# A change to a kernel

A Trainium2 kernel in raw Bass. Each change is traced through the code before it is run; then its result is given, and at the end why.

## The inputs

From the reference program:

~~~python
D_MODEL = 1024
BATCH = 1
SEQ = 512
DEPTH = 2
N_MIXERS = 2
N_HEADS = 8
QK_NOPE_DIM = 128
QK_ROPE_DIM = 64
V_HEAD_DIM = 128
Q_LORA_RANK = 512
KV_LORA_RANK = 256
ROPE_THETA = 10000.0
Q_BLOCK = 128
POOL_WINDOWS = (2, 4, 8, 16)
N_POOL_GROUPS = len(POOL_WINDOWS)
POOL_GROUP_DIM = D_MODEL // N_POOL_GROUPS
D_FF_DENSE = 2688
N_EXPERTS = 8
TOP_K = 2
D_FF_EXPERT = 1344
MOE_BLOCK = 256
RMS_EPS = 1e-6
N_MLA_LAYERS = (DEPTH + 1) // 2
N_POOL_LAYERS = DEPTH // 2
kernel_name = "hybrid_mla_pool_moe_decoder"
_drawn_inputs = setup_inputs
def setup_inputs(seed: int = 0) -> dict:
    key = jax.random.key(seed)
    ks = iter(jax.random.split(key, 32))
    def w(shape, fan_in):
        return jax.random.normal(next(ks), shape, jnp.float32) * (fan_in ** -0.5)
    def gain(shape):
        return 1.0 + 0.05 * jax.random.normal(next(ks), shape, jnp.float32)
    LA, LB = N_MLA_LAYERS, N_POOL_LAYERS
    x = jax.random.normal(next(ks), (BATCH, SEQ, D_MODEL), jnp.float32)
    positions = (jnp.arange(SEQ, dtype=jnp.int32)[None, :]
                 + jax.random.randint(next(ks), (BATCH, 1), 0, 1024, dtype=jnp.int32))
    return {
        "x": x,
        "positions": positions,
        "attn_norm": gain((DEPTH, D_MODEL)),
        "ffn_norm": gain((DEPTH, D_MODEL)),
        "mla_w_down": w((LA, D_MODEL, Q_LORA_RANK + KV_LORA_RANK + QK_ROPE_DIM), D_MODEL),
        "mla_q_norm": gain((LA, Q_LORA_RANK)),
        "mla_w_uq": w((LA, Q_LORA_RANK, N_HEADS * (QK_NOPE_DIM + QK_ROPE_DIM)), Q_LORA_RANK),
        "mla_kv_norm": gain((LA, KV_LORA_RANK)),
        "mla_w_ukv": w((LA, KV_LORA_RANK, N_HEADS * (QK_NOPE_DIM + V_HEAD_DIM)), KV_LORA_RANK),
        "mla_w_o": w((LA, N_HEADS * V_HEAD_DIM, D_MODEL), N_HEADS * V_HEAD_DIM),
        "pool_w": w((LB, N_POOL_GROUPS, POOL_GROUP_DIM, POOL_GROUP_DIM), POOL_GROUP_DIM),
        "pool_scale": gain((LB, D_MODEL)),
        "ffn_w_gate": w((LA, D_MODEL, D_FF_DENSE), D_MODEL),
        "ffn_w_up": w((LA, D_MODEL, D_FF_DENSE), D_MODEL),
        "ffn_w_down": w((LA, D_FF_DENSE, D_MODEL), D_FF_DENSE),
        "moe_router": w((LB, D_MODEL, N_EXPERTS), D_MODEL),
        "moe_w_gate": w((LB, N_EXPERTS, D_MODEL, D_FF_EXPERT), D_MODEL),
        "moe_w_up": w((LB, N_EXPERTS, D_MODEL, D_FF_EXPERT), D_MODEL),
        "moe_w_down": w((LB, N_EXPERTS, D_FF_EXPERT, D_MODEL), D_FF_EXPERT),
        "final_norm": gain((D_MODEL,)),
    }
def setup_inputs(seed=0):
    import zlib
    import numpy as np
    out = dict(_drawn_inputs(seed))
    spreads = {}
    factors = {'mla_q_norm': 2.741}
    for name, (base, spread) in spreads.items():
        noise = np.random.default_rng([zlib.crc32(name.encode()), seed]).standard_normal(out[name].shape)
        drawn = base * np.exp(spread * noise) if base else spread * noise
        out[name] = __import__('jax').numpy.asarray(drawn.astype(out[name].dtype))
    for name, factor in factors.items():
        out[name] = (out[name] * factor).astype(out[name].dtype)
    return out
~~~

## The kernel

This version passes the check below. Parts that the changes do not touch are left out, as marked.

~~~python
from contextlib import ExitStack
import concourse.bass as bass
import numpy as np
from concourse import mybir
F32 = mybir.dt.float32
F32R = mybir.dt.float32r
BF16 = mybir.dt.bfloat16
I32 = mybir.dt.int32
ACT = mybir.ActivationFunctionType
ALU = mybir.AluOpType
AX = mybir.AxisListType
P = 128
D = 1024
S = 512
T = S // P
KD = D // P
H = 8
NOPE = 128
ROPE = 64
# ... lines 20 to 25 left out
FG = 3
# ... lines 27 to 29 left out
FEF = FE // P
FTAIL = FE - FEF * P
WINDOWS = (2, 4, 8, 16)
WMAX = max(WINDOWS)
GD = D // len(WINDOWS)
EPS = 1e-6
SCALE = (NOPE + ROPE) ** -0.5
# ... lines 37 to 46 left out
ROUND = 1.5 * 2.0 ** 23
TWO_PI = (6.28125, 0.00193500518798828125, 2 * np.pi - 6.28125 - 0.00193500518798828125)
PI_IN = 3.1415925
UNIT = 1024
SLOTS = 8
STAGES = 8
STAGES_OWN = 6
class plan_weights:
    def __init__(self):
        self.at = {}
        flat = []
        def add(name, slots, stages, twice=()):
# ... lines 59 to 74 left out
        last, uses, seen = {}, [0] * STAGES, {}
# ... lines 76 to 101 left out
def trunk(nc, a, out):
    plan = plan_weights()
    with ExitStack() as ctx:
        def sb(name, shape, dt=F32):
            return ctx.enter_context(nc.sbuf_tensor(name, shape, dt))
        def sem(name):
            return ctx.enter_context(nc.semaphore(name))
        bank = [ctx.enter_context(nc.psum_tensor(f"bank{b}", [P, 512], F32)) for b in range(8)]
        w_hi = sb("w_hi", [P, SLOTS, UNIT], F32R)
        w_lo = sb("w_lo", [P, SLOTS, UNIT], F32R)
# ... lines 112 to 120 left out
        ident = sb("ident", [P, P])
# ... lines 122 to 126 left out
        band = sb("band", [P, 4, P + WMAX])
        band0 = sb("band0", [P, 4, WMAX])
        krT = sb("krT", [P, S])
        qr_now = sb("qr_now", [P, S])
        router = sb("router", [P, KD, E])
# ... lines 132 to 143 left out
        posi = sb("posi", [P, T], I32)
# ... lines 145 to 148 left out
        cqT_hi, cqT_lo = (m[:, 0:4 * S].rearrange("p (k s) -> p k s", k=4) for m in (act_hi_mem, act_lo_mem))
        ckvT_hi, ckvT_lo = (m[:, 4 * S:6 * S].rearrange("p (k s) -> p k s", k=2) for m in (act_hi_mem, act_lo_mem))
        f_hi, f_lo = (m[:, 0:FG * S].rearrange("p (k s) -> p k s", k=FG) for m in (act_hi_mem, act_lo_mem))
        def view(at, n, k=None):
            v = scratch[:, at:at + n]
            return v if k is None else v.rearrange("p (k n) -> p k n", k=k)
        xn = view(0, T * D, T)
# ... lines 156 to 158 left out
        freq = view(5120, ROPE // 2)
        posf = view(5152, T)
        angle, turns, folded, over = (view(5184 + P * n, P, T) for n in range(4))
        trig_arg = view(7808, 384).rearrange("p (a t n) -> p a t n", a=3, t=T)
        gain = view(8192, D)
        qn = view(0, 1024, 2)
# ... lines 165 to 170 stand in the diff
        f_silu = view(4096, 1024, 2)
        f_act = view(5120, 1024, 2)
        xnT = [view(4096 + 1024 * n, 1024, 8) for n in range(2)]
        pscale = view(6144, 1024)
# ... lines 175 to 178 left out
        band_first = view(7168, 4 * (P + WMAX), 4)
# ... lines 180 to 182 left out
        yT = view(6144, KD * C, KD)
        xT = view(6144 + KD * C, KD * C, KD)
# ... lines 185 to 187 left out
        y_in = view(0, 8 * D, 8)
        def stage(s):
            return stage_own[:, s, :] if s < STAGES_OWN else stage_more[:, s - STAGES_OWN, :]
        xbuf = nc.dram_tensor("xbuf", (XROWS, D), F32, kind="Internal").ap()
# ... lines 192 to 197 stand in the diff
        pos_landed = sem("pos_landed")
        router_landed = sem("router_landed")
        pscale_landed = sem("pscale_landed")
# ... lines 201 to 219 left out
        xn_ready = sem("xn_ready")
        dve_step = sem("dve_step")
        trig_ready = sem("trig_ready")
# ... lines 223 to 230 left out
        cT_lo = sem("cT_lo")
# ... lines 232 to 234 left out
        ropeT_done = sem("ropeT_done")
        qr_ready = sem("qr_ready")
# ... lines 237 to 263 left out
        z_done = sem("z_done")
# ... lines 265 to 286 left out
        gains = {"attn0": a["attn_norm"][0:1], "ffn0": a["ffn_norm"][0:1], "attn1": a["attn_norm"][1:2],
# ... lines 288 to 296 left out
        def _(sp):
            def load(name, j, pieces, i=0, job=0):
                back = plan.back(name, j)
                if name in ("step", "tail"):
                    sp.wait_ge(expert_used, plan.unit(name, j, i, job) - (back - 1) + (AHEAD - plan.split))
                elif name == "pre":
                    sp.wait_ge(weight_lo, plan.split)
                elif back is not None:
                    sp.wait_ge(weight_lo, plan.unit(name, j, i, job) - (back - 1))
                s = plan.stage(name, j)
                for dst, src in pieces(stage(s)):
                    sp.dma_start(dst, src).then_inc(landed[s], 16)
            def cols(st, k, n):
                return st[:, 0:k * n].rearrange("p (k n) -> p k n", k=k)
            def x_in(t):
                sp.dma_start(h[:, t, :], a["x"][0, t * P:(t + 1) * P, :]).then_inc(x_landed[t], 16)
# ... lines 313 to 318 stand in the diff
            for k in range(4, 6):
                rows("down", k)
            x_in(2)
# ... lines 322 to 324 left out
            for j in range(2):
                load("rope", j, lambda st: [(st[:, m * 512:m * 512 + 512].rearrange("p (h n) -> p h n", h=H),
                                             w_uq[:, 2 * j + m, :].rearrange("p (h n) -> p h n", h=H)[:, :, NOPE:])
                                            for m in range(2)])
            with sp.Fori(0, H // 2) as pair:
# ... lines 330 to 334 left out
            with sp.Fori(0, FI) as i:
# ... lines 336 to 347 left out
            sp.wait_ge(routed, 1)
            jobs = sp.value_load(table[0:1, 0:1], min_val=E, max_val=JMAX)
            with sp.Fori(0, jobs) as job:
                e = sp.value_load(table[0:1, bass.ds(job + 1, 1)], min_val=0, max_val=E - 1)
                e_next = sp.value_load(table[0:1, bass.ds(job + 2, 1)], min_val=0, max_val=E - 1)
# ... lines 353 to 356 left out
                with sp.Fori(0, (FEF - 2) // 2) as i:
# ... lines 358 to 365 left out
                sp.wait_ge(scattered, 16 * 2 * T)
                sp.wait_ge(xT_done, 1)
# ... lines 368 to 371 left out
            sp.wait_ge(out_stored, 16 * T)
        @block.gpsimd
        def _(pool):
            steps = [0]
            def link(ins):
                steps[0] += 1
                ins.then_inc(pool_step, 1)
                pool.wait_ge(pool_step, steps[0])
            g = nc.gpsimd
            g.memset(eps_t[:, :], EPS).then_inc(eps_ready, 1)
            g.memset(ident[:, :], 0.0)
            link(g.memset(ident_b[:, :], 0.0))
            for m in (ident, ident_b):
# ... lines 385 to 391 stand in the diff
            link(g.memset(before_b[:, :], 1.0))
            g.affine_select(out=causal[:, :], in_=causal[:, :], compare_op=ALU.is_ge, fill=NEG, base=0,
                            pattern=[[-1, P]], channel_multiplier=1)
            g.affine_select(out=before_b[:, :], in_=before_b[:, :], compare_op=ALU.is_ge, fill=0.0, base=-1,
                            pattern=[[1, P]], channel_multiplier=-1).then_inc(consts_ready, 1)
            pool.dma_start(gain_c[:, 0:QR], a["mla_q_norm"].partition_broadcast(P).rearrange("p o d -> p (o d)")
                           ).then_inc(gainc_landed, 16)
            pool.dma_start(gain_c[:, QR:], a["mla_kv_norm"].partition_broadcast(P).rearrange("p o d -> p (o d)")
# ... lines 400 to 406 left out
            for n, w in enumerate(WINDOWS):
                g.memset(band[:, n, :], 1.0 / w)
                g.iota(band0[:, n, :], [[1, WMAX]], base=1, channel_multiplier=0, allow_small_or_imprecise_dtypes=True
# ... lines 410 to 415 left out
            for n, w in enumerate(WINDOWS):
                for m, width in ((band, P + WMAX), (band0, WMAX)):
# ... lines 418 to 421 left out
                link(g.tensor_tensor(band[:, n, 0:P], band[:, n, 0:P], ident[:, :], ALU.subtract))
                link(g.tensor_tensor(band0[:, n, :], band0[:, n, :], ident[:, 0:WMAX], ALU.subtract))
            pool.sem_inc(consts_ready, 1)
            pool.wait_ge(down_freed, KD)
            half = (JMAX + 2) // 2 * C
            for rows in (xbuf[0:half, :], xbuf[half:, :], ybuf[E * C:, :]):
                pool.dma_start(rows.rearrange("(p r) (c n) -> p (r c) n", p=ZP, n=P),
                               zeros[0:ZP, :].unsqueeze(1).broadcast_to([ZP, rows.shape[0] // ZP * (D // P), P])
                               ).then_inc(zero_stored, 16)
            pool.wait_ge(pv_done, H)
            pool.wait_ge(pT_dve, H)
            pool.wait_ge(xn_ready, T)
            g.iota(iota_c, [[1, C]], base=0, channel_multiplier=0, allow_small_or_imprecise_dtypes=True
                   ).then_inc(iotas_ready, 1)
            link(g.tensor_copy(band_first, band[:, :, :]))
            g.tensor_copy(band_first[:, :, 0:WMAX], band0[:, :, :]).then_inc(consts_ready, 1)
            pool.dma_start(gain, gains["ffn0"].partition_broadcast(P).rearrange("p o d -> p (o d)")).then_inc(gain_landed, 16)
            pool.wait_ge(xn_ready, 2 * T)
            pool.dma_start(gain, gains["attn1"].partition_broadcast(P).rearrange("p o d -> p (o d)")).then_inc(gain_landed, 16)
            pool.dma_start(pscale, a["pool_scale"].partition_broadcast(P).rearrange("p o d -> p (o d)")
                           ).then_inc(pscale_landed, 16)
            pool.wait_ge(xn_ready, 3 * T)
            pool.dma_start(gain, gains["ffn1"].partition_broadcast(P).rearrange("p o d -> p (o d)")).then_inc(gain_landed, 16)
            pool.wait_ge(routed, 1)
            pool.wait_ge(zero_stored, 48)
            for c in range(2 * T):
                pool.indirect_dma_start(out=xbuf, out_offset=bass.IndirectOffsetOnAxis(ap=dest[:, c:c + 1], axis=0),
                                        in_=xn[:, c % T, :], in_offset=None).then_inc(scattered, 16)
# ... lines 450 to 470 left out
        def _(act):
            s = nc.scalar
            steps = [0]
            def link(ins):
                steps[0] += 1
                ins.then_inc(act_step, 1)
                act.wait_ge(act_step, steps[0])
            def split(name, j, i=0, job=0, n=UNIT, parts=P):
                st, sl = plan.stage(name, j), plan.slot(name, j)
                act.wait_ge(landed[st], plan.landed(name, j, i, job))
                s.copy(w_hi[0:parts, sl, 0:n], stage(st)[0:parts, 0:n]).then_inc(weight_hi, 1)
            def norm_std(q, t):
                link(s.activation(xn[:, t, :], h[:, t, :], ACT.Square, scale=D ** -0.5, accum_out=sumsq[:, q:q + 1]))
# ... lines 484 to 490 left out
            act.dma_start(posi[:, :], a["positions"].rearrange("o (t p) -> p (o t)", p=P),
                          allow_slow_non_contiguous=True).then_inc(pos_landed, 16)
            act.dma_start(freq, a["rope_freq"].partition_broadcast(P).rearrange("p o d -> p (o d)")
                          ).then_inc(freq_landed, 16)
# ... lines 495 to 499 left out
            def c_std_of(t):
                if t < T - 1:
                    act.wait_ge(c_done, t + 1)
                else:
                    act.wait_ge(down_freed, KD)
                b = 4 + 2 * (t % 2)
                s.activation(cn[:, t % 2, 0:QR], bank[b][:, :], ACT.Square, scale=QR ** -0.5, accum_out=sumsq[:, 16 + t:17 + t])
                link(s.activation(cn[:, t % 2, QR:QR + KVR], bank[b + 1][:, 0:KVR], ACT.Square, scale=KVR ** -0.5,
                                  accum_out=sumsq[:, 20 + t:21 + t]))
                s.activation(rms[:, 16 + t:17 + t], sumsq[:, 16 + t:17 + t], ACT.Sqrt, bias=eps_t[:, 0:1])
                s.activation(rms[:, 20 + t:21 + t], sumsq[:, 20 + t:21 + t], ACT.Sqrt, bias=eps_t[:, 0:1]).then_inc(c_std, 1)
            def c_hi(t):
                act.wait_ge(cT_done, t + 1)
                tok = slice(t * P, (t + 1) * P)
                s.copy(cqT_hi[:, :, tok], bank[2][:, :].rearrange("p (k n) -> p k n", k=4))
                s.copy(ckvT_hi[:, :, tok], bank[3][:, 0:2 * P].rearrange("p (k n) -> p k n", k=2)).then_inc(cT_hi, 1)
# ... lines 516 to 523 left out
            x_std(2)
            x_std(3)
            act.wait_ge(trig_ready, 1)
            s.activation(sin_t[:, :, 32:64], trig_arg[:, 0], ACT.Sin)
# ... lines 528 to 535 stand in the diff
            c_hi(1)
            c_std_of(2)
            for j in range(4):
                act.wait_ge(down_freed, j + 1)
# ... lines 540 to 546 stand in the diff
                s.mul(qn[:, hd, :], bank[4][:, :], SCALE).then_inc(q_ready, 1)
            c_hi(2)
            c_std_of(3)
            qr_out(0)
            c_hi(3)
            qr_out(1)
            q_out(0, 0)
            qr_out(2)
            qr_out(3)
            act.wait_ge(qr_ready, T)
            s.copy(qr_now[:, :], qrT[:, 0, :])
            q_out(0, 1)
            act.wait_ge(k_done, 2)
            for j in range(2):
                split("pair", j, 1)
            def attention(pair, more, between):
# ... lines 563 to 574 left out
                def head_out(hd):
                    act.wait_ge(pv_done, pair * 2 + hd + 1)
                    s.copy(oT_hi[:, bass.ds(pair * 2 + hd, 1), :], bank[3][:, :].unsqueeze(1)).then_inc(o_hi, 1)
# ... lines 578 to 584 left out
                if more:
                    s.copy(qr_now[:, :].unsqueeze(1), qrT[:, bass.ds(pair + 1, 1), :])
# ... lines 587 to 599 left out
            with act.Fori(0, H // 2 - 2) as pair:
                attention(pair, True, next_pair(pair))
            attention(H // 2 - 2, True, lambda place: [split("wo", k) for k in ((0,), (1, 2), (3,), (4, 5))[place]])
            act.wait_ge(k_done, H)
            attention(H // 2 - 1, False, lambda place: [split("wo", k) for k in ((6,), (7,), (), ())[place]])
# ... lines 605 to 642 left out
            for d in range(KD):
                act.wait_ge(z_done, d + 1)
# ... lines 645 to 683 left out
            act.dma_start(gain, gains["final"].partition_broadcast(P).rearrange("p o d -> p (o d)")).then_inc(final_landed, 16)
# ... lines 685 to 696 left out
        def _(pe):
            t_ = nc.tensor
            def mm3(dst, st_hi, st_lo, mv_hi, mv_lo, start, stop, check=False):
                t_.matmul(dst, st_lo, mv_hi, start=start, stop=False, skip_group_check=check)
                t_.matmul(dst, st_hi, mv_lo, start=False, stop=False, skip_group_check=check)
                return t_.matmul(dst, st_hi, mv_hi, start=False, stop=stop, skip_group_check=check)
# ... lines 703 to 705 left out
            def transposes(src, banks):
                for k in range(8):
                    last = t_.transpose(bank[banks[k // 4]][:, k % 4 * P:k % 4 * P + P], src[:, k * P:(k + 1) * P], ident[:, :])
                return last
            def norm_T(q, t, banks=(0, 1)):
                pe.wait_ge(xn_ready, q + 1)
# ... lines 712 to 714 left out
                transposes(xn[:, t, :], banks).then_inc(xnT_done, 1)
            def tok(t):
                return slice(t * P, (t + 1) * P)
            def down(t, between=None):
# ... lines 719 to 722 left out
                def part(k, half):
                    lo, hi = ((0, QR), (QR, DOWN))[half]
                    sl = weights("down", k)
                    return mm3(bank[b + half][:, 0:hi - lo], hnT_hi[:, k, tok(t)], hnT_lo[:, k, tok(t)],
                               w_hi[:, sl, lo:hi], w_lo[:, sl, lo:hi], k == 0, k == KD - 1)
                for k in range(KD):
                    if k == 6 and between:
                        between()
                    for half in range(2):
                        last = part(k, half)
# ... lines 733 to 736 left out
            def latents_T(t):
                pe.wait_ge(c_ready, t + 1)
                if t:
                    pe.wait_ge(cT_lo, t)
                for k in range(7):
                    last = t_.transpose(bank[2 + k // 4][:, k % 4 * P:k % 4 * P + P], cn[:, t % 2, k * P:(k + 1) * P],
                                        ident[:, :])
# ... lines 744 to 747 left out
            down(1, lambda: norm_T(2, 2))
            norm_T(3, 3)
            latents_T(0)
# ... lines 751 to 770 stand in the diff
                return m[:, k, hd, :]
            def wkv(part, k):
                m = (w_hi, w_lo)[part][:, plan.slot("pair", 1), :].rearrange("p (k h n) -> p k h n", k=2, h=2)
                return m[:, k]
            def q_head(pair, hd, first=False):
                if not first:
                    pe.wait_ge(q_ready, 2 * pair + hd)
                weights("pair", 0, pair)
                for k in range(4):
                    last = mm3(bank[4][:, :], wq(0, k, hd), wq(1, k, hd), cqT_hi[:, k, :], cqT_lo[:, k, :], k == 0, k == 3)
                last.then_inc(q_done, 1)
            def k_head(pair, hd, first=False):
# ... lines 783 to 785 left out
                for k in range(2):
                    last = mm3(bank[5][:, :], wkv(0, k)[:, hd, 0:NOPE], wkv(1, k)[:, hd, 0:NOPE],
                               ckvT_hi[:, k, :], ckvT_lo[:, k, :], k == 0, k == 1)
                last.then_inc(k_done, 1)
            def values(pair, first=False):
# ... lines 791 to 793 left out
                for t in range(T):
                    for k in range(2):
                        last = mm3(bank[6 + t // 2][:, t % 2 * 256:t % 2 * 256 + 256].rearrange("p (h n) -> p h n", h=2),
                                   ckvT_hi[:, k, tok(t)], ckvT_lo[:, k, tok(t)], wkv(0, k)[:, :, NOPE:], wkv(1, k)[:, :, NOPE:],
                                   k == 0, k == 1)
                last.then_inc(v_done, 1)
# ... lines 800 to 817 stand in the diff
                def scores(hd):
                    if hd == 0:
                        pe.wait_ge(q_ready, pair * 2 + 2)
                        pe.wait_ge(k_ready, pair * 2 + 2)
                    r = slice(ROPE * hd, ROPE * hd + ROPE)
                    for qb in range(T):
# ... lines 824 to 826 left out
                        t_.matmul(dst[:, 0:n], qn[:, hd, tok(qb)], kn[:, hd, 0:n], start=True, stop=False)
                        t_.matmul(dst[:, 0:n], qr_now[r, tok(qb)], krT[r, 0:n], start=False, stop=False)
                        t_.matmul(dst[:, tok(qb)], ident_b[:, :], causal[:, :], start=False, stop=True
                                  ).then_inc(scores_done, 1)
                def turn(hd):
                    for qb in range(T):
                        pe.wait_ge(probs_ready, pair * 8 + 4 * hd + qb + 1)
                        at = qb * (qb + 1) // 2 * P
                        for kb in range(qb + 1):
                            col = (qb - kb) * P + (256 if kb == 3 else 0)
                            last = t_.transpose(bank[min(kb, 2)][:, col:col + P],
                                                probs[:, hd, at + kb * P:at + kb * P + P], ident[:, :])
                    last.then_inc(pT_done, 1)
                def head_out(hd):
# ... lines 841 to 843 left out
                    for kb, at in enumerate((0, 512, 896, 1152)):
                        last = t_.matmul(bank[3][:, kb * P:S], v_nat[:, kb, hd * VD:(hd + 1) * VD],
# ... lines 846 to 853 left out
            def next_pair(pair):
                def filler(place):
                    if place == 0:
                        q_head(pair + 1, 0)
                    elif place == 1:
                        k_head(pair + 1, 0)
                    elif place == 2:
                        values(pair + 1)
                        q_head(pair + 1, 1)
# ... lines 863 to 865 left out
            with pe.Fori(0, H // 2 - 1) as pair:
                attention(pair, next_pair(pair))
            def wo_part(t, k):
                sl = weights("wo", k)
                for half in range(2):
                    at = slice(512 * half, 512 * half + 512)
                    last = mm3(bank[4 + 2 * (t % 2) + half][:, :], oT_hi[:, k, tok(t)], oT_lo[:, k, tok(t)],
# ... lines 873 to 877 left out
            def first_heads(place):
                if place == 2:
                    pe.wait_ge(v_ready, H)
# ... lines 881 to 894 left out
            for k in range(H):
# ... lines 896 to 898 left out
            def gate_or_up(i, j, q):
                sl = weights("ffn", 2 * j + q, i)
                for k in range(KD):
                    last = mm3(bank[2 * (j % 2) + q][:, :], w_hi[:, sl, k * P:(k + 1) * P], w_lo[:, sl, k * P:(k + 1) * P],
                               hnT_hi[:, k, :], hnT_lo[:, k, :], k == 0, k == KD - 1)
                return last
            def first_tile():
                for lo, hi in ((0, S - P), (S - P, S)):
                    if lo:
                        pe.wait_ge(xnT_lo, 2 * T)
                    for q in range(2):
                        sl = weights("ffn", q)
# ... lines 911 to 915 left out
                        for k in range(KD):
                            last = mm3(bank[q][:, lo:hi], w_hi[:, sl, k * P:(k + 1) * P], w_lo[:, sl, k * P:(k + 1) * P],
                                       hnT_hi[:, k, lo:hi], hnT_lo[:, k, lo:hi], k == 0 and lo == 0, k == KD - 1 and hi == S,
                                       check=True)
                return last
            def ffn(i, first=False):
# ... lines 922 to 930 left out
                sl = [weights("ffn", 2 * FG + j, i) for j in range(FG)]
                pe.wait_ge(act_lo, i * FG + 2)
                for half in range(2):
                    at = slice(512 * half, 512 * half + 512)
                    for j in range(FG):
                        if j == 2 and half == 0:
                            pe.wait_ge(act_lo, i * FG + 3)
                        for t in range(T):
# ... lines 939 to 942 left out
                            last = mm3(bank[4 + t][:, :], f_hi[:, j, tok(t)], f_lo[:, j, tok(t)],
                                       w_hi[:, sl[j], at], w_lo[:, sl[j], at], j == 0, j == FG - 1)
                            if j == FG - 1:
                                last.then_inc(ffn_done, 1)
            ffn(0, first=True)
# ... lines 948 to 962 stand in the diff
                    sl = weights("pool", g // 2)
                    for k in range(2):
                        at = ((g % 2) * 2 + k) * GD
                        last = mm3(bank[mix_bank[t] + g // 2][:, g % 2 * GD:g % 2 * GD + GD],
                                   zT_hi[:, 2 * g + k, tok(t)], zT_lo[:, 2 * g + k, tok(t)],
                                   w_hi[:, sl, at:at + GD], w_lo[:, sl, at:at + GD], k == 0, k == 1)
                if groups[-1] == 3:
                    last.then_inc(mix_done, 1)
            def rows_T(t):
                pe.wait_ge(xn_ready, 3 * T + t + 1)
                pe.wait_ge(xnT_hi, 2 * T + t)
                pe.wait_ge(xnT_lo, 2 * T + t)
                transposes(xn[:, t, :], (6, 7)).then_inc(xnT_done, 1)
            def logits(t):
                pe.wait_ge(xnT_hi, 2 * T + t + 1)
                pe.wait_ge(xnT_lo, 2 * T + t + 1)
                for k in range(KD):
                    last = t_.matmul(bank[2][0:E, tok(t)], router[:, k, :], xnT[t % 2][:, k, :], start=k == 0, stop=k == KD - 1)
# ... lines 981 to 986 left out
            pe.wait_ge(z_lo, KD)
# ... lines 988 to 999 left out
            for t in range(T):
                last = t_.transpose(bank[2][:, t * E:(t + 1) * E], logitsT[:, tok(t)], ident[0:E, 0:E])
            last.then_inc(logits_done, 1)
            pe.wait_ge(chosen, 1)
            for t in range(T):
                for c in range(t + 1):
                    last = t_.matmul(bank[5][:, t * E:(t + 1) * E], (before_b if c == t else ones_b)[:, :], picked[:, c, :],
                                     start=c == 0, stop=c == t)
            for c in range(T):
                last = t_.matmul(bank[5][:, T * E:(T + 1) * E], ones_b[:, :], picked[:, c, :], start=c == 0, stop=c == T - 1)
            last.then_inc(rank_done, 1)
            x_banks = ((1, 0), (7, 3), (3, 6))
            def first_x():
                pe.wait_ge(sel_ready, 1)
                for k in range(KD):
# ... lines 1015 to 1039 left out
            def down_tile(name, j, par, prod, i=0, job=0, first=False, final=False):
# ... lines 1041 to 1043 left out
                for k in range(KD):
                    col = k % 3 * C
                    last = t_.matmul(bank[4 + k // 3][:, col:col + C], w[0:n, k * P:(k + 1) * P], e_act[0:n, par, :],
                                     start=first and k % 3 == 0, stop=final, skip_group_check=True)
# ... lines 1048 to 1056 left out
            with pe.Fori(0, jobs) as job:
                acts = job * MACTS + FT
                turns = (FEF - 2) // 2 - 1
# ... lines 1060 to 1064 left out
                with pe.Fori(0, turns) as i:
# ... lines 1066 to 1069 left out
                down_tile("step", 3, 1, acts + (2 * turns + 2), turns, job)
                gate_up("step", 4, 1, turns, job)
# ... lines 1072 to 1082 left out
                for q in range(2):
                    for k in range(KD):
                        last = t_.transpose(bank[4 + 2 * q + k // 4][0:CH, k % 4 * P:k % 4 * P + P], yT[:, k, q * CH:(q + 1) * CH],
                                            ident[:, :])
                last.then_inc(y_nat_done, 1)
        @block.vector
        def _(dve):
            v = nc.vector
            steps = [0]
            def link(ins):
                steps[0] += 1
                ins.then_inc(dve_step, 1)
                dve.wait_ge(dve_step, steps[0])
            def split(name, j, i=0, job=0, n=UNIT, parts=P):
                st, sl = plan.stage(name, j), plan.slot(name, j)
                dve.wait_ge(weight_hi, plan.unit(name, j, i, job) + 1)
                v.tensor_tensor(w_lo[0:parts, sl, 0:n], stage(st)[0:parts, 0:n], w_hi[0:parts, sl, 0:n],
                                ALU.subtract).then_inc(weight_lo, 1)
            def norm_rows(q, t):
# ... lines 1102 to 1108 stand in the diff
                dve.wait_ge(xnT_hi, q + 1)
                for b in range(2):
                    at = (slice(None), slice(4 * b, 4 * b + 4), slice(t * P, (t + 1) * P))
                    last = v.tensor_tensor(hnT_lo[at], bank[banks[b]][:, :].rearrange("p (k n) -> p k n", k=4), hnT_hi[at],
                                           ALU.subtract)
                last.then_inc(xnT_lo, 1)
            def rotate(out_, tmp, q, heads, t):
                n = len(range(*t.indices(T)))
                shape = [P, n, heads, ROPE]
                half = [P, n, heads, ROPE // 2]
                v.tensor_tensor(out_, q, cos_t[:, t, :].unsqueeze(2).broadcast_to(shape), ALU.mult)
                v.tensor_tensor(tmp[..., 0:32], q[..., 32:64], sin_t[:, t, 0:32].unsqueeze(2).broadcast_to(half), ALU.mult)
                link(v.tensor_tensor(tmp[..., 32:64], q[..., 0:32], sin_t[:, t, 32:64].unsqueeze(2).broadcast_to(half),
                                     ALU.mult))
                return v.tensor_tensor(out_, out_, tmp, ALU.add)
            def latents(t):
                dve.wait_ge(c_std, t + 1)
                v.reciprocal(rms[:, 16 + t:17 + t], rms[:, 16 + t:17 + t])
                link(v.reciprocal(rms[:, 20 + t:21 + t], rms[:, 20 + t:21 + t]))
                b = 4 + 2 * (t % 2)
                c = cn[:, t % 2, :]
                v.scalar_tensor_tensor(c[:, 0:QR], bank[b][:, :], rms[:, 16 + t:17 + t], gain_c[:, 0:QR], ALU.mult, ALU.mult)
                v.scalar_tensor_tensor(c[:, QR:QR + KVR], bank[b + 1][:, 0:KVR], rms[:, 20 + t:21 + t], gain_c[:, QR:],
                                       ALU.mult, ALU.mult)
                kr = c[:, QR + KVR:DOWN]
                link(rotate(kr.unsqueeze(1).unsqueeze(1), krope_tmp[:, 0, :].unsqueeze(1).unsqueeze(1),
                            bank[b + 1][:, KVR:KVR + ROPE].unsqueeze(1).unsqueeze(1), 1, slice(t, t + 1)))
                v.tensor_copy(c[:, DOWN:DOWN + ROPE], kr).then_inc(c_ready, 1)
            def latents_lo(t):
                dve.wait_ge(cT_hi, t + 1)
                tok = slice(t * P, (t + 1) * P)
                v.tensor_tensor(cqT_lo[:, :, tok], bank[2][:, :].rearrange("p (k n) -> p k n", k=4), cqT_hi[:, :, tok],
                                ALU.subtract)
# ... lines 1142 to 1148 stand in the diff
            norm_rows(1, 1)
            for k in range(4, 8):
                split("down", k, n=DOWN)
# ... lines 1152 to 1178 stand in the diff
            latents_lo(1)
            latents(2)
            for j in range(4):
# ... lines 1182 to 1189 stand in the diff
                v.tensor_copy(kn[:, hd, :], bank[5][:, :]).then_inc(k_ready, 1)
            def v_out(hd):
                for b in range(2):
                    last = v.tensor_copy(v_nat[:, 2 * b:2 * b + 2, hd * VD:(hd + 1) * VD],
# ... lines 1194 to 1197 left out
            latents(3)
# ... lines 1199 to 1203 left out
            dve.wait_ge(ropeT_done, T)
# ... lines 1205 to 1211 left out
            def attention(pair, more, between):
                def softmax(hd):
# ... lines 1214 to 1218 left out
                    def divide(qb):
# ... lines 1220 to 1224 left out
                        v.tensor_scalar(probs[:, hd, at:at + n], probs[:, hd, at:at + n], row_inv[:, col:col + 1], None,
                                        ALU.mult).then_inc(probs_ready, 1)
# ... lines 1227 to 1235 left out
                def head_out(hd):
                    dve.wait_ge(o_hi, pair * 2 + hd + 1)
                    at = bass.ds(pair * 2 + hd, 1)
                    v.tensor_tensor(oT_lo[:, at, :], bank[3][:, :].unsqueeze(1), oT_hi[:, at, :],
                                    ALU.subtract).then_inc(o_lo, 1)
# ... lines 1241 to 1265 left out
            def add_attention(t):
                if t < T - 1:
                    dve.wait_ge(wo_done, t + 1)
                else:
                    dve.wait_ge(wo_freed, H)
# ... lines 1271 to 1286 left out
            def ffn_act(i, j):
# ... lines 1288 to 1292 left out
                v.tensor_tensor(f_lo[:, j, :], f_act[:, j % 2, :], f_hi[:, j, :], ALU.subtract).then_inc(act_lo, 1)
            def pool_scale():
                dve.wait_ge(pscale_landed, 16)
                for j in range(2):
# ... lines 1297 to 1299 left out
                    v.tensor_tensor(w, w, scale.unsqueeze(2).broadcast_to([P, 2, 2, GD]), ALU.mult).then_inc(pool_scaled, 1)
            def ffn(i, following, scaling=None):
# ... lines 1302 to 1308 left out
                for half in range(2):
                    following(half)
                    at = slice(512 * half, 512 * half + 512)
                    for t in range(T):
                        dve.wait_ge(ffn_done, i * 8 + 4 * half + t + 1)
                        v.tensor_tensor(h[:, t, at], bank[4 + t][:, :], h[:, t, at], ALU.add).then_inc(h_ffn, 1)
# ... lines 1315 to 1319 left out
            for d in range(KD):
                dve.wait_ge(z_hi, d + 1)
                v.tensor_tensor(zT_lo[:, d, :], bank[d][:, :], zT_hi[:, d, :], ALU.subtract).then_inc(z_lo, 1)
# ... lines 1323 to 1374 left out
            v.tensor_tensor(picked[:, :, :], first, second, ALU.add).then_inc(chosen, 1)
# ... lines 1376 to 1459 left out
~~~

## The check

Each version is built for the chip and then run in the instruction-level simulator with its race detector on. The run must end, and the outputs must be finite and agree with the reference within bounds. A version can fail by a data race, a semaphore race, a deadlock, NaN or inf, wrong values, a read of memory that it has not written, or a refusal by the build. The simulator fills memory that was never written with NaN and refuses most reads of bytes that still belong to an earlier tile. The race detector takes semaphore waits and drains, with what follows from them, as order. Queue order serves between TensorE's matmuls and transposes, except in the row-tile case below; on another engine it does not order a compute instruction's write after an earlier compute instruction's read, whatever the distance. It also counts as data races, when nothing orders them, two engines on one PSUM bank and 32-partition quadrant, reads included; two matmuls from different row tiles of one tiling mode into one bank and quadrant; and two Pool instructions in which different Q7 cores both read or both write the same 16 partitions, the cores being counted from each operand's start partition. A wait on an engine's compute instruction covers its earlier compute instructions. Most reads of SBUF or PSUM bytes last written under another tensor's name are refused, padding included.

## Change 1, to the kernel above

~~~diff
--- before.py
+++ after.py
@@ -165,6 +165,7 @@
         kn = view(1024, 1024, 2)
         v_nat = view(2048, 1024, T)
         qrT = view(3072, 2048, H // 2)
+        rope_bank = (0, 1, 4, 0)
         rotated, rope_tmp = ([view(1024 + (t % 2) * 1024 + 512 * n, 512) for t in range(T)] for n in range(2))
         probs = view(5120, 2560, 2)
         probsT = view(7680, 1280)
@@ -192,6 +193,7 @@
         ybuf = nc.dram_tensor("ybuf", (JMAX * C, D), F32, kind="Internal").ap()
         landed = [sem(f"landed{s}") for s in range(STAGES)]
         x_landed = [sem(f"x_landed{t}") for t in range(T)]
+        attn_gain_landed = sem("attn_gain_landed")
         gain_landed = sem("gain_landed")
         gainc_landed = sem("gainc_landed")
         freq_landed = sem("freq_landed")
@@ -313,6 +315,7 @@
             def rows(name, k):
                 load(name, k, lambda st: [(st[:, 0:rows_of[name].shape[1]], rows_of[name][k * P:(k + 1) * P, :])])
             x_in(0)
+            sp.dma_start(gain, gains["attn0"].partition_broadcast(P).rearrange("p o d -> p (o d)")).then_inc(attn_gain_landed, 16)
             for k in range(4):
                 rows("down", k)
             x_in(1)
@@ -385,7 +388,6 @@
                 last = g.affine_select(out=m[:, :], in_=m[:, :], compare_op=ALU.not_equal, fill=1.0, base=0,
                                        pattern=[[-1, P]], channel_multiplier=1)
             last.then_inc(consts_ready, 1)
-            pool.dma_start(gain, gains["attn0"].partition_broadcast(P).rearrange("p o d -> p (o d)")).then_inc(gain_landed, 16)
             g.memset(causal[:, :], 0.0)
             g.memset(zeros[:, :], 0.0)
             g.memset(ones_b[:, :], 1.0)
@@ -528,8 +530,8 @@
             s.activation(cos_t[:, :, 0:32], trig_arg[:, 1], ACT.Sin)
             s.activation(cos_t[:, :, 32:64], trig_arg[:, 1], ACT.Sin)
             s.activation(sin_t[:, :, 0:32], trig_arg[:, 2], ACT.Sin).then_inc(trig_done, 1)
+            c_std_of(0)
             norm_hi(2, 2)
-            c_std_of(0)
             norm_hi(3, 3)
             c_hi(0)
             c_std_of(1)
@@ -540,7 +542,7 @@
                 split(("rope", "pair")[j // 2], j % 2)
             def qr_out(t):
                 act.wait_ge(ropeT_done, t + 1)
-                s.mul(qrT[:, :, t * P:(t + 1) * P], bank[t % 2][:, :].rearrange("p (k n) -> p k n", k=4), SCALE
+                s.mul(qrT[:, :, t * P:(t + 1) * P], bank[rope_bank[t]][:, :].rearrange("p (k n) -> p k n", k=4), SCALE
                       ).then_inc(qr_ready, 1)
             def q_out(pair, hd):
                 act.wait_ge(q_done, 2 * pair + (hd + 1))
@@ -751,20 +753,19 @@
             down(2)
             latents_T(1)
             def rope_q(t):
-                if t < 2:
-                    pe.wait_ge(cT_lo, t + 1)
-                else:
-                    pe.wait_ge(qr_ready, t - 1)
+                pe.wait_ge(cT_lo, t + 1)
+                if t == 3:
+                    pe.wait_ge(qr_ready, 1)
                 for k in range(4):
                     sl = weights("rope", k // 2)
                     at = slice(k % 2 * 512, k % 2 * 512 + 512)
-                    last = mm3(bank[t % 2][:, :], cqT_hi[:, k, tok(t)], cqT_lo[:, k, tok(t)], w_hi[:, sl, at], w_lo[:, sl, at],
+                    last = mm3(bank[rope_bank[t]][:, :], cqT_hi[:, k, tok(t)], cqT_lo[:, k, tok(t)], w_hi[:, sl, at], w_lo[:, sl, at],
                                k == 0, k == 3)
                 last.then_inc(rope_done, 1)
             def rope_T(t):
                 pe.wait_ge(rope_ready, t + 1)
                 for k in range(4):
-                    last = t_.transpose(bank[t % 2][:, tok(k)], rotated[t][:, tok(k)], ident[:, :])
+                    last = t_.transpose(bank[rope_bank[t]][:, tok(k)], rotated[t][:, tok(k)], ident[:, :])
                 last.then_inc(ropeT_done, 1)
             def wq(part, k, hd):
                 m = (w_hi, w_lo)[part][:, plan.slot("pair", 0), :].rearrange("p (k h n) -> p k h n", k=4, h=2)
@@ -800,18 +801,17 @@
             down(3, lambda: rope_q(0))
             latents_T(2)
             rope_q(1)
+            rope_q(2)
             rope_T(0)
             latents_T(3)
-            pe.wait_ge(cT_lo, 3)
-            rope_q(2)
             rope_T(1)
-            pe.wait_ge(cT_lo, T)
-            q_head(0, 0, True)
             rope_q(3)
             rope_T(2)
+            pe.wait_ge(qr_ready, 3)
+            q_head(0, 0, True)
             k_head(0, 0, True)
+            rope_T(3)
             values(0, True)
-            rope_T(3)
             q_head(0, 1)
             k_head(0, 1)
             def attention(pair, filler):
@@ -948,15 +948,15 @@
             with pe.Fori(0, FI - 1) as i:
                 ffn(i + 1)
             pe.wait_ge(consts_ready, 4)
-            for t in range(T):
-                pe.wait_ge(xn_ready, 2 * T + t + 1)
-                for d in range(KD):
-                    n = P + WMAX if t < T - 1 else P
-                    bands = (band_first if t == 0 else band)[:, d // 2, 0:n]
-                    last = t_.matmul(bank[d][:, t * P:t * P + n], xn[:, t, d * P:(d + 1) * P], bands,
-                                     start=t == 0, stop=t == T - 1, skip_group_check=True)
-                    if t == T - 1:
-                        last.then_inc(z_done, 1)
+            for t, d in [(t, d) for t in range(2) for d in range(KD)] + [(t, d) for d in range(KD) for t in range(2, T)]:
+                if d == 0:
+                    pe.wait_ge(xn_ready, 2 * T + t + 1)
+                n = P + WMAX if t < T - 1 else P
+                bands = (band_first if t == 0 else band)[:, d // 2, 0:n]
+                last = t_.matmul(bank[d][:, t * P:t * P + n], xn[:, t, d * P:(d + 1) * P], bands,
+                                 start=t == 0, stop=t == T - 1, skip_group_check=True)
+                if t == T - 1:
+                    last.then_inc(z_done, 1)
             mix_bank = (0, 2, 4, 0)
             def mix(t, groups):
                 for g in groups:
@@ -1102,7 +1102,10 @@
                 dve.wait_ge(std_ready, q + 1)
                 col = q if q < 4 * T else q - 4 * T
                 link(v.reciprocal(rms[:, col:col + 1], rms[:, col:col + 1]))
-                dve.wait_ge(gain_landed, 16 * (q // T + 1))
+                if q < T:
+                    dve.wait_ge(attn_gain_landed, 16)
+                else:
+                    dve.wait_ge(gain_landed, 16 * (q // T))
                 v.scalar_tensor_tensor(xn[:, t, :], h[:, t, :], rms[:, col:col + 1], gain, ALU.mult, ALU.mult
                                        ).then_inc(xn_ready, 1)
             def norm_lo(q, t, banks=(0, 1)):
@@ -1142,7 +1145,22 @@
                 v.tensor_copy(krT[:, tok], bank[3][:, 2 * P:3 * P])
                 v.tensor_tensor(ckvT_lo[:, :, tok], bank[3][:, 0:2 * P].rearrange("p (k n) -> p k n", k=2),
                                 ckvT_hi[:, :, tok], ALU.subtract).then_inc(cT_lo, 1)
+            dve.wait_ge(pos_landed, 16)
+            dve.wait_ge(freq_landed, 16)
+            link(v.tensor_copy(posf, posi[:, :]))
+            link(v.tensor_tensor(angle, posf.unsqueeze(2).broadcast_to([P, T, 32]),
+                                 freq.unsqueeze(1).broadcast_to([P, T, 32]), ALU.mult))
+            link(v.tensor_scalar(turns, angle, 1 / (2 * np.pi), ROUND, ALU.mult, ALU.add))
+            link(v.tensor_scalar(turns, turns, ROUND, None, ALU.subtract))
             norm_rows(0, 0)
+            for part in TWO_PI:
+                link(v.scalar_tensor_tensor(angle, turns, -part, angle, ALU.mult, ALU.add))
+            link(v.tensor_scalar(over, angle, np.pi / 2, 2 * np.pi, ALU.is_gt, ALU.mult))
+            link(v.scalar_tensor_tensor(folded, angle, np.pi / 2, over, ALU.add, ALU.subtract))
+            v.tensor_scalar(trig_arg[:, 0], angle, PI_IN, -PI_IN, ALU.min, ALU.max)
+            v.tensor_scalar(trig_arg[:, 1], folded, PI_IN, -PI_IN, ALU.min, ALU.max)
+            link(v.tensor_scalar(over, angle, -1.0, None, ALU.mult))
+            v.tensor_scalar(trig_arg[:, 2], over, PI_IN, -PI_IN, ALU.min, ALU.max).then_inc(trig_ready, 1)
             norm_lo(0, 0)
             for k in range(4):
                 split("down", k, n=DOWN)
@@ -1152,27 +1170,12 @@
             norm_lo(1, 1)
             norm_rows(2, 2)
             norm_rows(3, 3)
-            dve.wait_ge(pos_landed, 16)
-            dve.wait_ge(freq_landed, 16)
-            link(v.tensor_copy(posf, posi[:, :]))
-            link(v.tensor_tensor(angle, posf.unsqueeze(2).broadcast_to([P, T, 32]),
-                                 freq.unsqueeze(1).broadcast_to([P, T, 32]), ALU.mult))
-            link(v.tensor_scalar(turns, angle, 1 / (2 * np.pi), ROUND, ALU.mult, ALU.add))
-            link(v.tensor_scalar(turns, turns, ROUND, None, ALU.subtract))
-            for part in TWO_PI:
-                link(v.scalar_tensor_tensor(angle, turns, -part, angle, ALU.mult, ALU.add))
-            link(v.tensor_scalar(over, angle, np.pi / 2, 2 * np.pi, ALU.is_gt, ALU.mult))
-            link(v.scalar_tensor_tensor(folded, angle, np.pi / 2, over, ALU.add, ALU.subtract))
-            v.tensor_scalar(trig_arg[:, 0], angle, PI_IN, -PI_IN, ALU.min, ALU.max)
-            v.tensor_scalar(trig_arg[:, 1], folded, PI_IN, -PI_IN, ALU.min, ALU.max)
-            link(v.tensor_scalar(over, angle, -1.0, None, ALU.mult))
-            v.tensor_scalar(trig_arg[:, 2], over, PI_IN, -PI_IN, ALU.min, ALU.max).then_inc(trig_ready, 1)
             dve.wait_ge(counts_ready, len(WINDOWS))
             v.reciprocal(band0[:, :, :], band0[:, :, :]).then_inc(counts_inv, 1)
             dve.wait_ge(trig_done, 1)
             dve.wait_ge(gainc_landed, 32)
+            latents(0)
             norm_lo(2, 2)
-            latents(0)
             norm_lo(3, 3)
             latents_lo(0)
             latents(1)
@@ -1182,8 +1185,10 @@
                 split(("rope", "pair")[j // 2], j % 2)
             def rotate_q(t):
                 dve.wait_ge(rope_done, t + 1)
+                if t == 2:
+                    dve.wait_ge(ropeT_done, 1)
                 shape = "p (t h n) -> p t h n"
-                q, out_, tmp = (m.rearrange(shape, t=1, h=H) for m in (bank[t % 2][:, :], rotated[t], rope_tmp[t]))
+                q, out_, tmp = (m.rearrange(shape, t=1, h=H) for m in (bank[rope_bank[t]][:, :], rotated[t], rope_tmp[t]))
                 rotate(out_, tmp, q, H, slice(t, t + 1)).then_inc(rope_ready, 1)
             def k_out(pair, hd):
                 dve.wait_ge(k_done, 2 * pair + (hd + 1))
~~~

### Trace

1. The diff, hunk by hunk.
- `rope_bank = (0, 1, 4, 0)` is a new tuple of PSUM banks for rope tiles 0 to 3.
- `attn_gain_landed` is a new semaphore. The `attn0` gain load moves from the Pool queue to SP, after `x_in(0)`.
- ACT: `c_std_of(0)` moves ahead of `norm_hi(2, 2)`. `qr_out` reads `bank[rope_bank[t]]`.
- PE: `rope_q` waits `cT_lo >= t + 1`, and for t == 3 also `qr_ready >= 1`. `rope_q` and `rope_T` use `rope_bank`.
- PE order becomes rope_q(1), rope_q(2), rope_T(0), latents_T(3), rope_T(1), rope_q(3), rope_T(2), wait `qr_ready >= 3`, q_head(0,0), k_head(0,0), rope_T(3), values, q_head(0,1), k_head(0,1).
- PE: the pooling matmuls run t = 0, 1 over all d, then t = 2, 3 inside each d.
- DVE: `norm_rows` waits `attn_gain_landed` for q < T, otherwise `gain_landed >= 16 * (q // T)`.
- DVE: the trig chain moves around `norm_rows(0, 0)`. `latents(0)` goes ahead of `norm_lo(2, 2)`.
- DVE: `rotate_q` uses `rope_bank`, and t == 2 waits `ropeT_done >= 1`.

2. Gain load. Is any count off by one? `attn_gain_landed` has one printed DMA of 16, and the waits for q = 0..3 ask 16. `gain_landed` now gets ffn0, attn1, ffn1: 16, 32, 48. The waits at q = 4, 8 and 12 ask 16, 32 and 48. The ffn0 overwrite of `gain` waits `pool.wait_ge(xn_ready, T)`, which follows the four readers of attn0. The SP load is a plain copy with no cast, legal on that queue. Closed.

3. Trig chain. `posf` is 5152..5156, the four angle arrays are 5184..5696, `trig_arg` is 7808..8192 and `gain` starts at 8192; `xn` ends at 4096. These ranges do not meet. The waits on `pos_landed` and `freq_landed` moved with the reads. ACT issues both DMAs in printed code before `x_std(2)`. Within the chain each dependent step is wrapped in `link`; `turns` is linked before `norm_rows(0, 0)`, so the split leaves no open dependency. `trig_done` is still waited before `latents(0)`. Closed.

4. `c_std_of(0)` before `norm_hi(2, 2)`. Could this form a cycle? It waits `c_done >= 1`, which belongs to tile 0's down projection; `norm_T(2, 2)` is issued inside `down(1, ...)`. Tile 0's projection therefore does not need `norm_hi(2, 2)` on the printed order. On DVE, `latents(0)` likewise waits only `c_std >= 1`. The placement of `cn` and some lines of `down` are left out, so overlap of `cn` with `xn` cannot be decided.

5. Bank 4 for rope tile 2. Tile 2's down projection used the bank pair starting at 4, read by `c_std_of(2)` and `latents(2)`. Can `rope_q(2)` overwrite it early? `latents_T(2)` precedes it with `pe.wait_ge(c_ready, t + 1)`, that is 3. `latents(2)` increments `c_ready` only after its reads, and itself waited `c_std >= 3`. Both readers are ordered. `down(3)` has b = 6, as the matching reads `b = 4 + 2 * (t % 2)` show.

6. Rotation buffers. `rotated[2]` shares 1024..1536 with `rotated[0]`. The new `dve.wait_ge(ropeT_done, 1)` orders its writer after rope_T(0). For t = 3, `rotated[3]` shares with `rotated[1]`; rope_T(1) precedes rope_q(3) on PE, and rotate_q(3) waits `rope_done >= 4`. The Trainium skill says matmuls complete in program order, so that wait covers rope_T(1).

7. Bank 0 for rope tile 3: `qr_ready >= 1` means ACT has read bank 0 of tile 0. DVE's read of that bank preceded rope_T(0). Ordered.

8. Bank 4 is next written by `q_head(0, 0)`. Its guard is `pe.wait_ge(qr_ready, 3)`. Who brings `qr_ready` to 3? The printed increment is in `qr_out(t)`, one each; `act.wait_ge(qr_ready, T)` with T = 4 after four calls agrees with that total.

9. ACT's printed order after the splits is:
`c_hi(2)`, `c_std_of(3)`, `qr_out(0)`, `c_hi(3)`, `qr_out(1)`, `q_out(0, 0)`, `qr_out(2)`, `qr_out(3)`.
The diff has no hunk there: old line 540 maps to 542 and old 751 to 753, the same offset, so the order stands. Values: after `qr_out(0)` the count is 1; after `qr_out(1)` it is 2. Then `q_out(0, 0)` runs `act.wait_ge(q_done, 2 * pair + (hd + 1))`, that is `q_done >= 1`.

10. Who raises `q_done` to 1? `last.then_inc(q_done, 1)` at the end of `q_head`, whose first call is `q_head(0, 0, True)`. PE reaches it only after `pe.wait_ge(qr_ready, 3)`.
- PE holds at `qr_ready >= 3`, value 2.
- ACT holds at `q_done >= 1`, value 0.
- The third `qr_ready` increment is in `qr_out(2)`, behind `q_out(0, 0)` on ACT's own stream.
Each needs the other. Could ACT pass its wait and run `qr_out(2)` first? The wait sits in ACT's own instruction stream and the Trainium skill gives ScalarE a strict FIFO, so no.

11. Was this present before? The old code had only `pe.wait_ge(cT_lo, T)` ahead of `q_head(0, 0, True)`, and old rope_q(3) waited `qr_ready >= 2`, met by `qr_out(1)` before `q_out`. The demand for 3 is new and comes from tile 2's use of bank 4.

12. Do earlier stages reach this point? rope_q(3) needs `qr_ready >= 1`, given by `qr_out(0)` after rope_T(0). rope_T(1) and rope_T(2) need `rope_ready` 2 and 3 from DVE; the order of DVE's calls here is left out. Whether or not those pass, the pair in steps 9 and 10 can never complete.

13. Pooling loop. `d == 0` occurs at each t: (0,0), (1,0), (2,0), (3,0), so waits for `xn_ready` 9, 10, 11, 12 all stand before their first reads. In each bank the order stays t = 0, 1, 2, 3, with `start` only at t = 0, so accumulation in overlap columns is unchanged. `z_done` still rises once per d, after t = 3. Harmless.

14. Weighing. Gain counts, trig buffers, rotation buffers, bank reuse and the pooling order close on printed lines. The placement of `cn` remains undecided. The certain fault is the cycle between `pe.wait_ge(qr_ready, 3)` ahead of `q_head(0, 0, True)` and ACT's `q_out(0, 0)` ahead of `qr_out(2)`; it holds on every schedule. The forecast is that the kernel stops with PE and ACT waiting on each other.

Verdict before the run: it deadlocks (chance of passing: 2 in 100).

### Result

The version deadlocked.

~~~text
DeadlockException: Deadlock detected!
simulate(): machine quiescent with 11 timeline(s) still parked — deadlock:
  Core 0: PE waits for ACT, ACT waits for PE.
  The program has branches, so an instruction said to be still to come may never run.
  Core 0: PE is stuck at I-1610 (EventSemaphore, just before kernel.py:702): qr_ready (Sem157) is 2 and must be >= 3. ACT I-683 (Activation, kernel.py:545) would add 1, but comes 1 instruction after I-681, where ACT is stuck; 1 more instruction would add to it.
  Core 0: ACT is stuck at I-681 (Activation, kernel.py:549): q_done (Sem158) is 0 and must be >= 1. PE I-1622 (Matmult, kernel.py:704) would add 1, but comes 12 instructions after I-1610, where PE is stuck; 3 more instructions would add to it.
  Core 0: PL is stuck at I-465 (EventSemaphore, just before kernel.py:436): pv_done (Sem172) is 0 and must be >= 8. PE I-1768 (Matmult, kernel.py:845) would add 1, but comes 123 instructions after I-1610, where PE is stuck; 3 more instructions would add to it.
  Core 0: D
~~~

## Trying a fix

Steps 8 to 10 found this cycle. The message matches: PE at I-1610 sees `qr_ready` 2 of 3, ACT at I-681 sees `q_done` 0 of 1, and I-683 in `qr_out(2)` stands behind it. ACT must run `qr_out(2)` before `q_out(0, 0)`; the bank 4 guard must stay.

~~~diff
--- before.py
+++ after.py
@@ -553,6 +553,6 @@
             c_hi(3)
             qr_out(1)
+            qr_out(2)
             q_out(0, 0)
-            qr_out(2)
             qr_out(3)
             act.wait_ge(qr_ready, T)
~~~

`qr_out(2)` needs `ropeT_done >= 3`, which `rope_T(2)` supplies before PE waits for `qr_ready >= 3`. PE can then issue `q_head(0, 0, True)`, which releases `q_out(0, 0)`. `qr_out(3)` stays behind it and needs only `rope_T(3)`, which does not depend on `q_ready`. No count changes. The remaining risk is a fault after the stop, in the left-out DVE order or the reordered pooling, or a race over the undecided placement of `cn`. Chance of passing: 88 in 100.

The patched version passed the check.

The pass confirms that the cycle is gone and that the check finds no second fault behind it; the patched version was not run on a chip. The patch cures the fault: the guard on bank 4 and all of the change stay. It adds no order that the guard does not already force, since `q_out(0, 0)` needs the first `q_head`, which already waits for `qr_out(2)`. No single hunk was tested alone.

## Why change 1 failed

The deciding rule is that an engine does not pass its own blocked wait. The Trainium skill's PSUM page calls the ScalarE queue strict FIFO, and PE's wait likewise precedes the `q_head` code. Before the change rope tile 2 used bank 0, so the first `q_head` needed no third `qr_ready` increment. A chip run of the failing version would hang as well (not run).

The trace in hindsight. The forecast was right, and steps 8 to 10 decided it.

Step 11's words "only `pe.wait_ge(cT_lo, T)`" hold for the wait that stands directly ahead of `q_head(0, 0, True)`, but not for the whole stream before it: earlier in the old PE stream `rope_q(2)` also waited for `qr_ready >= 1`. That was met by `qr_out(0)`, so the conclusion stands.

Step 12 left open whether `rope_T(1)` and `rope_T(2)` pass their waits, since DVE's call order is left out; PE standing at the later `qr_ready` wait settles that they do. Step 4 left the placement of `cn` open; the patched version keeps the changed order of `c_std_of(0)` and `latents(0)`, so the check found no fault there.

To carry over. When a change adds a wait for another engine's n-th increment, read that engine's stream up to the n-th increment and check that no wait before it needs, directly or through a third engine, work that the waiting engine issues after the new wait.
